# A change to a kernel

A Trainium2 kernel in Tile for eight cores. Each change is traced through the code before it is run; then its result is given, and at the end why.

## The inputs

From the reference program:

~~~python
D_MODEL = 1024
BATCH = 1
SEQ = 1024
DEPTH = 2
GRID_W = 64
CTX_LEN = 256
HEAD_DIM = 64
NA_HEADS = 6
NA_DIM = NA_HEADS * HEAD_DIM
NA_ROWS = 8
NA_COLS = 16
NA_QBLOCK = 16
NA_KSPAN = 32
HG_HEADS = 6
HG_DK = 64
HG_DV = 64
HG_DIM = HG_HEADS * HG_DV
HG_CHUNK = 64
CONV_DIM = 256
CONV_WIDTH = 3
MIX_DIM = NA_DIM + HG_DIM + CONV_DIM
N_EXPERTS = 16
EXPERT_DIM = 512
EC_CAPACITY_FACTOR = 2
ROPE_BASE = 10000.0
NORM_EPS = 1e-6
N_MOD = 6
kernel_name = 'hybrid_na_hgrn2_shortconv_ecmoe_dit'
_drawn_inputs = setup_float32
def setup_float32(seed: int = 0) -> dict:
    key = jax.random.key(0)
    ks = jax.random.split(key, 20)
    nrm = jax.random.normal
    d = D_MODEL
    in_cols = sum(_in_sizes())
    return {
        'x': nrm(ks[0], (BATCH, SEQ, d), jnp.float32),
        'c': nrm(ks[1], (BATCH, d), jnp.float32),
        'ctx': nrm(ks[2], (BATCH, CTX_LEN, d), jnp.float32),
        'c_ctx': nrm(ks[3], (d,), jnp.float32),
        'w_mod': nrm(ks[4], (DEPTH, d, N_MOD * d), jnp.float32) * (0.5 * d ** -0.5),
        'b_mod': 0.02 * nrm(ks[5], (DEPTH, N_MOD * d), jnp.float32),
        'norm1_w': 1.0 + 0.1 * nrm(ks[6], (DEPTH, d), jnp.float32),
        'w_in': nrm(ks[7], (DEPTH, d, in_cols), jnp.float32) * d ** -0.5,
        'na_q_norm': 1.0 + 0.1 * nrm(ks[8], (DEPTH, HEAD_DIM), jnp.float32),
        'na_k_norm': 1.0 + 0.1 * nrm(ks[9], (DEPTH, HEAD_DIM), jnp.float32),
        'na_rpb': 0.5 * nrm(ks[10], (DEPTH, NA_HEADS, 2 * NA_ROWS - 1, 2 * NA_COLS - 1), jnp.float32),
        'hg_lb_logits': nrm(ks[11], (2, DEPTH, HG_HEADS * HG_DK), jnp.float32),
        'hg_norm': 1.0 + 0.1 * nrm(ks[12], (DEPTH, HG_DV), jnp.float32),
        'conv_w': nrm(ks[13], (DEPTH, CONV_WIDTH, CONV_DIM), jnp.float32) * CONV_WIDTH ** -0.5,
        'w_out': nrm(ks[14], (DEPTH, MIX_DIM, d), jnp.float32) * MIX_DIM ** -0.5,
        'norm2_w': 1.0 + 0.1 * nrm(ks[15], (DEPTH, d), jnp.float32),
        'w_router': nrm(ks[16], (DEPTH, d, N_EXPERTS), jnp.float32) * d ** -0.5,
        'w_exp_gate': nrm(ks[17], (DEPTH, N_EXPERTS, d, EXPERT_DIM), jnp.float32) * d ** -0.5,
        'w_exp_up': nrm(ks[18], (DEPTH, N_EXPERTS, d, EXPERT_DIM), jnp.float32) * d ** -0.5,
        'w_exp_down': nrm(ks[19], (DEPTH, N_EXPERTS, EXPERT_DIM, d), jnp.float32) * EXPERT_DIM ** -0.5,
    }
def setup_float32(seed=0):
    import zlib
    import numpy as np
    out = dict(_drawn_inputs(seed))
    spreads = {}
    factors = {'ctx': 2.939, 'na_q_norm': 8.0, 'na_k_norm': 8.0, 'na_rpb': 6.267, 'hg_norm': 3.305}
    for name, (base, spread) in spreads.items():
        noise = np.random.default_rng([zlib.crc32(name.encode()), seed]).standard_normal(out[name].shape)
        drawn = base * np.exp(spread * noise) if base else spread * noise
        out[name] = jnp.asarray(drawn.astype(out[name].dtype))
    for name, factor in factors.items():
        out[name] = (out[name] * factor).astype(out[name].dtype)
    return out
def setup_inputs():
    return {k: jnp.asarray(v).astype(jnp.bfloat16) for k, v in setup_float32(0).items()}
~~~

## The kernel

This version passes the check below. Parts that the changes do not touch are left out, as marked.

~~~python
import numpy as np
# ... lines 2 to 7 stand in the diff
ALU = mybir.AluOpType
AX = mybir.AxisListType
G8 = [list(range(8))]
T, C, TC = 128, 32, 160
RB = 4
RSPLIT = 3
NEG = -1e30
FMIN = float(np.exp(-9.0))
def input_shard_spec():
    a = ("core_a", "core_b", "hbm")
    return {
        "x": (None, a, None),
        "ctx": (None, a, None),
        "w_mod": (None, None, a),
        "b_mod": (None, a),
        "w_exp_gate": (None, a, None, None),
        "w_exp_up": (None, a, None, None),
        "w_exp_down": (None, a, None, None),
    }
def _tables():
    t = {}
    eye = np.eye(128, dtype=np.float32)
    rot = np.zeros((128, 128), np.float32)
    for m in range(128):
        hb, i = divmod(m, 64)
        blk, j = divmod(i, 16)
        src = hb * 64 + (blk ^ 1) * 16 + j
        rot[src, m] = -1.0 if blk % 2 == 0 else 1.0
    bones = np.kron(np.eye(2), np.ones((64, 64))).astype(np.float32) / 64.0
    mk = np.zeros((128, 2, 128), np.float32)
    s = np.arange(128)
    same = (s[:, None] // 32) == (s[None, :] // 32)
    mk[:, 0] = same & (s[:, None] <= s[None, :])
    mk[:, 1] = same & (s[:, None] >= s[None, :])
    iota = np.tile(np.arange(128, dtype=np.float32), (128, 1))
    thr = np.where(s[None, :] < s[:, None], -1e-37, 0.0).astype(np.float32)
    sel = (s[:, None] % 32 == np.arange(32)[None, :]).astype(np.float32)
    flip = 8.0 * np.kron(np.eye(2), np.eye(64)[::-1]).astype(np.float32)
    t["cbf"] = np.concatenate([eye, bones, mk.reshape(128, -1), flip, sel], axis=1).astype(ml_dtypes.bfloat16)
    t["cb2"] = np.concatenate([iota, thr], axis=1).astype(ml_dtypes.bfloat16)
    cnt = np.tile(128.0 * (7 - np.arange(8, dtype=np.float32)), (128, 1))
    t["cf"] = np.concatenate([eye, rot, cnt], axis=1)
    inv = 10000.0 ** (-np.arange(16, dtype=np.float32) / 16.0)
    pc = np.zeros((8, 128, 320 + 192), np.float32)
    nam = np.full((8, 128, 10, 64), NEG, np.float32)
    for c in range(8):
        tok = np.arange(c * 128, c * 128 + 128)
        ar = (tok // 64).astype(np.float32)[:, None] * inv
        ac = (tok % 64).astype(np.float32)[:, None] * inv
        ang = np.concatenate([ar, ar, ac, ac], axis=-1).astype(np.float32)
        cs, sn = np.cos(ang).T, np.sin(ang).T
        pc[c, :, 0:128] = np.concatenate([cs, cs], 0)
        pc[c, :, 128:160] = 1.0
        pc[c, :, 160:288] = np.concatenate([sn, sn], 0)
        sm = np.zeros((2, 6, 16), np.float32)
        sm[0, 0:3, 0:8] = 1
        sm[0, 0:3, 8:8 + c] = 1
        sm[0, 3:6, 8:16] = 1
        sm[0, 3:6, c + 1:8] = 1
        sm[1, 0:3, 0:c] = 1
        sm[1, 3:6, 8 + c + 1:16] = 1
        pc[c, :, 320:] = sm.reshape(1, -1)
        kb = min(max(c - 2, 0), 3)
        for q in range(128):
            r, col = 2 * c + q // 64, q % 64
            rs = min(max(r - 4, 0), 8)
            w0 = min(max(col - 8, 0), 48)
            for j in range(10):
                if rs <= 2 * kb + j < rs + 8:
                    nam[c, q, j, w0:w0 + 16] = 0
    t["pc"] = pc
    t["nam"] = nam.reshape(8, 128, 640).astype(ml_dtypes.bfloat16)
    return t
def kernel(tc, ins, outs):
    nc = tc.nc
    V, S, Gp, PE = nc.vector, nc.scalar, nc.gpsimd, nc.tensor
    tabs = {k: nc.inline_tensor(v, name="tab_" + k) for k, v in _tables().items()}
    pid = nc.partition_id()
    kb = (0xFE40 >> (pid * 2)) % 4
    def exch(items):
        with tc.collective(replica_groups=G8, shared_outs=[it[0] for it in items], sems=len(items)) as cc:
            incs = []
            for sem, (o, i, kind, pat) in zip(cc.sems, items):
                incs.append(cc.remote_dma_broadcast_einops(o, i, remote_sem=sem, **{kind: pat}))
            for sem, inc, it in zip(cc.sems, incs, items):
                cc.wait_inc(sem, inc, acquire=[it[0]])
    from contextlib import ExitStack
    es = ExitStack()
    with es:
# ... lines 97 to 130 left out
        x_c = cp.tile([32, 1024], F32, name="x_c")
# ... lines 132 to 154 left out
        rel1 = (0x02444468 >> (pid * 4)) % 16
# ... lines 156 to 160 left out
        def rstd_(out, in_, scale):
            V.tensor_scalar(out, in_, scale, 1e-6, ALU.mult, ALU.add)
            return Gp.tensor_tensor(out, out, nhalf[0:out.shape[0]].to_broadcast(list(out.shape)), ALU.pow)
# ... lines 164 to 179 left out
        def load_win(l, gate=None, i0=0, i1=10, out=None):
            v_ = ins["w_in"][l].rearrange("(p k) n -> p k n", k=8)
            out = {} if out is None else out
            for i, ci in list(enumerate(WORD))[i0:i1]:
# ... lines 184 to 188 left out
        def adaln(l, wms, bm, mm):
# ... lines 190 to 195 left out
            exch([(modd[l][:].rearrange("a (r n) -> a r n", r=8), mm, "repeat", "R a n -> S a R n")])
        ET = mybir.EngineType
# ... lines 198 to 205 left out
        ss0 = cp.tile([128, 2], F32, name="ss0")
        bm0, mm0 = xbs[0:2, 2, 0:768], xn2[0:2, 1, 0:768]
        with ExitStack() as stk:
            cc0 = stk.enter_context(tc.collective(replica_groups=G8, shared_outs=[modd[0][:].rearrange("a (r n) -> a r n", r=8)], sems=1))
            stk.enter_context(tc.manual_schedule(engines={ET.SP, ET.Activation, ET.DVE, ET.Pool, ET.PE}))
# ... lines 211 to 221 left out
            for n, nm in enumerate(("norm1_w", "norm2_w")):
# ... lines 223 to 233 left out
            for n, nm in enumerate(("na_q_norm", "na_k_norm")):
# ... lines 235 to 246 left out
            V.tensor_copy(x_c[:], xcb)
            S.activation(xn0[:], x_l[:], AF.Square, accum_out=ss0[:, 0:1])
            S.activation(xn0c, x_c[:], AF.Square, accum_out=ss0[0:32, 1:2])
            rstd_(ss0[:, 0:1], ss0[:, 0:1], 1.0 / 1024)
            rstd_(ss0[0:32, 1:2], ss0[0:32, 1:2], 1.0 / 1024)
# ... lines 252 to 255 left out
            V.tensor_scalar(xn0[:], x_l[:], ss0[:, 0:1], None, ALU.mult)
            V.tensor_scalar(xn0c, x_c[:], ss0[0:32, 1:2], None, ALU.mult)
            V.tensor_tensor(mm0.rearrange("p (h f) -> p h f", h=2), pm[0:2].rearrange("p (h f) -> p h f", h=2)[:, :, 0:384], bm0.rearrange("p (h f) -> p h f", h=2), ALU.add)
            (sem,) = cc0.sems
            mo_ = modd[0][:].rearrange("a (r n) -> a r n", r=8)
            cc0.wait_inc(sem, cc0.remote_dma_broadcast_einops(mo_, mm0, remote_sem=sem, repeat="R a n -> S a R n"), acquire=[mo_])
            load_mc(0, nc.sync)
            nc.sync.dma_start(out=cbf[:], in_=tabs["cbf"][:])
            nc.sync.dma_start(out=pcs[:], in_=tabs["pc"][bass.ds(pid, 1)].rearrange("a p f -> (a p) f"))
# ... lines 265 to 284 left out
        for l in range(2):
# ... lines 286 to 300 left out
            def router_bp():
# ... lines 302 to 304 left out
                S.activation(brow[:, 0:nv], plb[:, 0:16 * nv].rearrange("p (v e) -> p v e", v=nv), AF.Copy, scale=-2.0)
            def router_x(v, np_, xt, xnb, xT):
                for kk in range(2):
# ... lines 308 to 314 left out
                    else:
                        S.activation(dst, src, AF.Copy)
                        S.activation(xnb[:], xt[:], AF.Square, accum_out=rst2[0:np_, v:v + 1])
                return rstd_(rst2[0:np_, v:v + 1], rst2[0:np_, v:v + 1], 1.0 / 1024)
            def router_l(v, np_, xt, xnb, af, xT):
# ... lines 320 to 326 left out
                S.activation(af[:], af[:], AF.Exp, bias=mxr[0:np_, 0:1], accum_out=mxr[0:np_, 1:2])
# ... lines 328 to 342 left out
            with tc.sbuf_pool(name="ap%d" % l, bufs=1, reuse_waits="tile") as ap:
# ... lines 344 to 364 left out
                manual = tc.manual_schedule(engines={ET.SP, ET.Activation, ET.DVE, ET.Pool, ET.PE})
# ... lines 366 to 373 left out
                attn = tc.collective(replica_groups=G8, shared_outs=[laall[:].rearrange("p r d g -> p r (d g)"), kall[:], kct[:], vcd[:], vall[:], kvall[0][:].rearrange("p r d v -> p r (d v)"), kvall[1][:].rearrange("p r d v -> p r (d v)"), zrcv[:]] + ([] if last else [mo1]), sems=8 if last else 9)
                with ExitStack() as stk:
                    cc = stk.enter_context(attn)
                    stk.enter_context(manual)
                    sems = list(cc.sems)
                    def exch_(items):
                        for o, i, kind, pat in items:
                            sem = sems.pop(0)
                            inc = cc.remote_dma_broadcast_einops(o, i, remote_sem=sem, **{kind: pat})
                            cc.wait_inc(sem, inc, acquire=[o])
                    hT = ap.tile([128, 8, 160], BF, name="hT", tag="hT")
                    layer_params()
                    if l == 0:
                        nc.sync.dma_start(out=nam[:], in_=tabs["nam"][bass.ds(pid, 1)].rearrange("a p f -> (a p) f"))
# ... lines 388 to 437 left out
                    def qk_proj(n, ci):
                        p = b1()
                        pfeat(ci, p)
                        S.activation(qkf[:, 2 * n], p[:, 0:480], AF.Copy)
                        S.activation(sq[:, 480 * n:480 * n + 480], p[:, 0:480], AF.Square)
# ... lines 443 to 491 left out
                    S.activation(v_l[:], pl[:, 0:384], AF.Copy)
                    S.activation(v_c[:], pc_[0:32, 0:384], AF.Copy)
                    exch_([
                        (laall[:].rearrange("p r d g -> p r (d g)"), lam[:].rearrange("p d g -> p (d g)"), "repeat", "R p f -> S p R f"),
                        (kall[:], qkT[:, 3:6, 0:128], "repeat", "R p b t -> S p b (R t)"),
                        (kct[:], qkT[:, 3:6, 128:160], "repeat", "R p b t -> S p b (R t)"),
                        (vcd[:], v_c[:], "repeat", "R p f -> S (R p) f"),
                        (vall[:], v_l[:], "repeat", "R p f -> S p R f"),
# ... lines 500 to 502 left out
                    S.activation(i_l[:], pl[:, 0:384], AF.Copy)
                    S.activation(i_c[:], pc_[0:32, 0:384], AF.Copy)
# ... lines 505 to 513 left out
                    S.activation(kc[:], ptc[0:32], AF.Copy)
# ... lines 515 to 517 left out
                    for g_, (kx, ix) in enumerate(((kl, i_l), (kc, i_c))):
# ... lines 519 to 523 left out
                    S.activation(summ[:, 1].rearrange("p d v -> p (d v)"), pkc[:, 512:896], AF.Copy)
                    exch_([
                        (kvall[0][:].rearrange("p r d v -> p r (d v)"), summ[:, 0].rearrange("p d v -> p (d v)"), "repeat", "R p f -> S p R f"),
                        (kvall[1][:].rearrange("p r d v -> p r (d v)"), summ[:, 1].rearrange("p d v -> p (d v)"), "repeat", "R p f -> S p R f"),
# ... lines 528 to 530 left out
                    S.activation(ee[:, 480:960], xi[:, 480:960], AF.Copy)
                    ph = b1()
                    pfeat(3, ph)
                    S.activation(hq[:], ph[:, 0:480], AF.Copy, scale=0.125)
# ... lines 535 to 626 left out
                    def na_r(h):
# ... lines 628 to 632 left out
                        S.activation(pb[:], sp[:, 0:896], AF.Exp, scale=0.125, bias=nm[:], accum_out=sums[:, h:h + 1])
                        pbs[h] = pb
                    pts = {}
                    def na_t(h, on_v):
# ... lines 637 to 643 left out
                        else:
                            S.activation(pt[:], ptp[:], AF.Copy)
# ... lines 646 to 655 left out
                    def ctx_s():
# ... lines 657 to 670 left out
                        for g_ in range(2):
                            S.activation(pb[:, g_], sp[:, 256 * g_:256 * g_ + 256], AF.Exp, scale=0.125, bias=nm[:, g_:g_ + 1], accum_out=sm[:, g_:g_ + 1])
# ... lines 673 to 738 left out
                    S.activation(u_s[:].rearrange("p b t -> p (b t)"), cps[1][:, 160:480], AF.Copy)
                    S.activation(bg[:].rearrange("p b t -> p (b t)"), cps[0][:, 0:320], AF.Copy)
# ... lines 741 to 747 left out
                    for i, col in enumerate((1, 128, 131, 162)):
                        V.tensor_copy(zs[:, :, i], zp[:, :, col])
                    exch_([(zrcv[:], zs[:].rearrange("p b i -> p (b i)"), "repeat", "R p f -> S p R f")])
# ... lines 751 to 815 left out
                    S.activation(klb[:], ptl[:], AF.Copy)
                    na_t(3, False)
                    na_a(5)
                    for d2 in range(3):
# ... lines 820 to 824 left out
                        S.activation(kv[:, 2 * d2:2 * d2 + 2].rearrange("p d c v -> p (d c v)"), pkv[:], AF.Copy)
# ... lines 826 to 870 left out
                    V.tensor_copy(zsel[:], zed[:, bass.ds(pid, 3)].rearrange("p r (b i) -> p r b i", b=2))
                    for i, (col, sl_, e_) in enumerate(((0, 0, 1), (129, 2, 0), (130, 0, 3), (163, 2, 2))):
# ... lines 873 to 883 left out
                    def gla_stats(np_, p):
# ... lines 885 to 887 left out
                        for hh in range(2):
                            S.activation(yv[:, hh], p[hh][0:np_, 0:192].rearrange("p (h v) -> p h v", h=3), AF.Square)
                        ms = ap.tile([128, 6], F32, name="ms", tag="ms", bufs=2)
                        V.tensor_reduce(ms[0:np_], y2, AX.X, ALU.add)
                        rstd_(ms[0:np_], ms[0:np_], 1.0 / 64)
# ... lines 893 to 917 left out
                    if not last:
                        sc_c = ap.tile([128, 6, 64], BF, name="sc1", tag="vct")
                        S.activation(sc_c[:].rearrange("p d v -> p (d v)"), pst1[:, 0:384], AF.Copy)
                    sc_l = ap.tile([128, 6, 64], BF, name="sc0", tag="v_l")
                    S.activation(sc_l[:].rearrange("p d v -> p (d v)"), pst[:, 0:384], AF.Copy)
# ... lines 923 to 942 left out
                    S.activation(mixT[:, 0:3], ptm[:, 0:3, 0:128], AF.Copy)
# ... lines 944 to 950 left out
                    S.activation(mixT[:, 3], ptm[:, 3, 0:128], AF.Copy)
# ... lines 952 to 970 left out
                    if not last:
                        exch_([(mo1, mm_, "repeat", "R a n -> S a R n")])
# ... lines 973 to 978 left out
                    if not last:
# ... lines 980 to 983 left out
                        S.activation(mixTc[:, 0:6], ptm2[:], AF.Copy)
                tc.hold_ready_signals(G8, hold.ins)
            with tc.sbuf_pool(name="ep%d" % l, bufs=1, reuse_waits="tile") as ap:
# ... lines 987 to 996 left out
                with ExitStack() as stk:
                    cc = stk.enter_context(tc.collective(replica_groups=G8, shared_outs=souts, sems=len(souts)))
                    stk.enter_context(tc.manual_schedule(engines={ET.SP, ET.Activation, ET.DVE, ET.Pool, ET.PE}))
                    sems = list(cc.sems)
                    def exch_(o, i, kind, pat):
                        sem = sems.pop(0)
                        inc = cc.remote_dma_broadcast_einops(o, i, remote_sem=sem, **{kind: pat})
                        cc.wait_inc(sem, inc, acquire=[o])
                    exch_(aw0[:], af0[:].rearrange("p (s e) -> p s e", s=8), "rearrange", "R p S e -> S p R e")
                    exch_(xall[:], xnb0[:], "repeat", "R p f -> S p R f")
# ... lines 1007 to 1033 left out
                    def rank_j(row, aw, rk, e, j, nj, lt, on_pool=False):
                        col = aw[:, j, e:e + 1]
                        jd = ap.tile([128, 128], BF, name="jd", tag="jd", bufs=2)
                        V.scalar_tensor_tensor(jd[:], row[:, 128 * j:128 * j + 128], col, thr, ALU.subtract, ALU.is_gt, accum_out=rk[:, 0, e, j:j + 1])
                        if j < nj - 1:
                            m_, o_ = 128 * (nj - 1 - j), loff(nj, j)
                            lj = lt[:, e, o_:o_ + m_]
                            if not on_pool:
                                V.tensor_scalar(lj, row[:, 128 * j + 128:nj * 128], col, 0.0, ALU.is_le, ALU.add, accum_out=rk[:, 1, e, j:j + 1])
                            else:
                                js = ap.tile([128, 512], BF, name="js", tag="js", bufs=2)
                                S.activation(js[:, 0:m_], lj, AF.Copy, accum_out=rk[:, 1, e, j:j + 1])
# ... lines 1046 to 1060 left out
                    if not last:
                        xct = ap.tile([32, 1024], F32, name="xct", tag="xcall")
                        def ctx_out(i):
# ... lines 1064 to 1067 left out
                            S.activation(xct[:, n0:n1], po2[0:32, 0:n1 - n0], AF.Copy)
# ... lines 1069 to 1097 left out
                    S.activation(rs16[:, 0, 0:512], prw[0][0][:], AF.Copy)
                    V.tensor_copy(rs16[:, 0, 512:1024], prw[0][1][:])
                    for hf in (1, 0):
                        S.activation(rs16[:, 1, 512 * hf:512 * hf + 512], prw[1][0][:, 512 * hf:512 * hf + 512], AF.Copy)
# ... lines 1102 to 1115 left out
                    if not last:
                        for eng, xs in ((Gp, slice(0, 512)), (V, slice(512, 1024))):
                            eng.tensor_tensor(xct[:, xs], xct[:, xs], grc[:, xs], ALU.mult)
                            eng.tensor_tensor(x_c[:, xs], x_c[:, xs], xct[:, xs], ALU.add)
                    rank_p(1, 3)
                    rank_oh(0, 8, rk0, prk0, oh0, 128)
                    if not last:
# ... lines 1123 to 1125 left out
                        router_x(1, 32, x_c, xnb1, xT1)
# ... lines 1127 to 1130 left out
                    if not last:
                        router_l(1, 32, x_c, xnb1, af1, xT1)
                        exch_(acd[:], af1[:].rearrange("p (s e) -> p s e", s=8), "rearrange", "R p S e -> S (R p) e")
                        exch_(xcd[:], xnb1[:], "repeat", "R p f -> S (R p) f")
# ... lines 1135 to 1150 left out
                    if not last:
# ... lines 1152 to 1160 left out
                        S.activation(rsc[:], prc[:], AF.Copy)
# ... lines 1162 to 1191 left out
                    def slot_major(v, e, nj, oh, cap):
# ... lines 1193 to 1199 left out
                        else:
                            S.activation(gts[v][0:cap, e], pg[0:cap], AF.Copy)
# ... lines 1202 to 1217 left out
                    def ffn_up(e):
                        for f2 in range(2):
                            pgu = b2()
                            for i, w in enumerate(ex[e]):
# ... lines 1222 to 1231 left out
                    def ffn_down(e):
                        for v, cap in reversed(vs):
                            ye = ap.tile([128, 1024], BF, name="ye%d_%d" % (v, e))
                            for hf in range(2):
# ... lines 1236 to 1239 left out
                                    V.tensor_scalar(ye[0:cap, 512 * hf:512 * hf + 512], py[0:cap, 0:512], vl[v][0:cap, e:e + 1], None, ALU.mult)
                                else:
                                    S.activation(ye[0:cap, 512 * hf:512 * hf + 512], py[0:cap, 0:512], AF.Copy, scale=vl[v][0:cap, e:e + 1])
                            ys[v].append(ye)
                    ffn_up(0)
                    gate_vals(0, 8, oh0, 128)
                    if not last:
                        vl[1] = ap.tile([128, 2], F32, name="vl1")
                        gate_vals(1, 2, oh1, 32)
                    ffn_up(1)
                    slot_major(0, 0, 8, oh0, 128)
                    if not last:
                        slot_major(1, 0, 2, oh1, 32)
                    ffn_down(0)
                    slot_major(0, 1, 8, oh0, 128)
                    if not last:
                        slot_major(1, 1, 2, oh1, 32)
                    ffn_down(1)
                    if not last:
                        late_params()
                NQ, QW = 4, 256
                yrcv = ap.tile([128, NQ, 8, QW], BF, name="yrcv", tag="big")
                ysnd = ap.tile([128, 8, 1024], BF, name="ysnd", tag="ysnd")
                souts = [yrcv[:, q] for q in range(NQ)]
                if not last:
                    ycs = ap.tile([128, 2, 1024], BF, name="ycs", tag="xcall")
                    ycd = nc.dram_tensor("ycd%d" % l, [256, 1024], BF)
                    ycg = nc.dram_tensor("ycg%d" % l, [256, 1024], BF)
                    ycr = ap.tile([128, 2, 1024], BF, name="ycr", tag="wd")
                    souts.append(ycg[:])
                else:
                    xf = ap.tile([128, NQ, 8, QW], BF, name="xf", tag="wd")
                    souts += [xf[:, q] for q in range(NQ)]
                with ExitStack() as stk:
                    cc = stk.enter_context(tc.collective(replica_groups=G8, shared_outs=souts, sems=len(souts)))
                    stk.enter_context(tc.manual_schedule(engines={ET.SP, ET.Activation, ET.DVE, ET.Pool, ET.PE}))
                    sems = list(cc.sems)
                    halves = [slice(0, 512), slice(512, 1024)]
                    quarts = [slice(QW * q, QW * q + QW) for q in range(NQ)]
                    if not last:
                        for j in range(2):
                            for hf, hs in enumerate(halves):
                                py = b1()
                                for e in range(2):
                                    PE.matmul(py[:], lhsT=gts[1][0:32, e, j], rhs=ys[1][e][0:32, hs], start=(e == 0), stop=(e == 1))
                                if hf:
                                    V.tensor_copy(ycs[:, j, hs], py[:])
                                else:
                                    S.activation(ycs[:, j, hs], py[:], AF.Copy)
                        nc.sync.dma_start(out=ycd[:].rearrange("(j p) f -> p j f", p=128), in_=ycs[:])
                    for q, qs in enumerate(quarts):
                        for j2 in range(4):
                            py = b1()
                            for jj in range(2):
                                for e in range(2):
                                    PE.matmul(py[:, QW * jj:QW * jj + QW], lhsT=gts[0][:, e, 2 * j2 + jj], rhs=ys[0][e][:, qs], start=(e == 0), stop=(e == 1), skip_group_check=True)
                            dst, src = ysnd[:, 2 * j2:2 * j2 + 2, qs], py[:].rearrange("p (j f) -> p j f", j=2)
                            if j2 % 2:
                                V.tensor_copy(dst, src)
                            else:
                                S.activation(dst, src, AF.Copy)
                        if q == 1 and not last:
                            exch_(ycg[:], ycd[:], "rearrange", "R (S p) f -> S (R p) f")
                            nc.sync.dma_start(out=ycr[:], in_=ycg[:].rearrange("(j p) f -> p j f", p=128))
                        exch_(yrcv[:, q], ysnd[:, :, qs], "rearrange", "R p S f -> S p R f")
                    def combine(np_, lhsT, srcs, gt, cs):
                        n = cs.stop - cs.start
                        pr_ = b1()
                        for i, src in enumerate(srcs):
                            PE.matmul(pr_[0:np_, 0:n], lhsT=lhsT, rhs=src, start=(i == 0), stop=(i == len(srcs) - 1))
                        tm = ap.tile([128, 512], F32, name="tm", tag="tm", bufs=2)
                        V.tensor_tensor(tm[0:np_, 0:n], pr_[0:np_, 0:n], gt[0:np_, cs], ALU.mult)
                        return tm[0:np_, 0:n]
                    if last:
                        xo = ap.tile([128, 1024], BF, name="xo")
                    else:
                        xn1 = xp.tile([128, 1024], F32, name="xn1", tag="wu0")
                        xn1c = xp.tile([32, 1024], F32, name="xn1c", tag="wu1")
                        ssq = cp.tile([128, NQ], F32, name="ssq")
                    def ctx_combine():
# ... lines 1320 to 1345 stand in the diff
~~~

## The check

Each version is built for the chip and then run in the instruction-level simulator with its race detector on. The run must end, and the outputs must be finite and agree with the reference within bounds. A version can fail by a data race, a semaphore race, a deadlock, NaN or inf, wrong values, a read of memory that it has not written, or a refusal by the build. The simulator fills memory that was never written with NaN and refuses most reads of bytes that still belong to an earlier tile. Tile gives a tile its slot at its first write; tiles of one tag take their slots in the order in which the code first writes them, while other ready work may be reordered; a deadlock over slots is found when the kernel is built. The race detector takes semaphore waits and drains, with what follows from them, as order. Queue order serves between TensorE's matmuls and transposes, except in the row-tile case below; on another engine it does not order a compute instruction's write after an earlier compute instruction's read, whatever the distance. It also counts as data races, when nothing orders them, two engines on one PSUM bank and 32-partition quadrant, reads included; two matmuls from different row tiles of one tiling mode into one bank and quadrant; and two Pool instructions in which different Q7 cores both read or both write the same 16 partitions, the cores being counted from each operand's start partition. A wait on an engine's compute instruction covers its earlier compute instructions. Most reads of SBUF or PSUM bytes last written under another tensor's name are refused, padding included.

## Change 1, to the kernel above

~~~diff
--- before.py
+++ after.py
@@ -2,6 +2,8 @@
 import ml_dtypes
 import concourse.bass as bass
 from concourse import mybir
+from concourse.libnrt import PhysicalAddress
+from concourse.replica_groups import get_dma_mask_from_physical, logical_to_physical_core_id
 BF = mybir.dt.bfloat16
 F32 = mybir.dt.float32
 AF = mybir.ActivationFunctionType
@@ -1320,26 +1322,37 @@
                         for hs in halves:
                             tm = combine(32, stack, [ycr[:, i, hs] for i in range(2)], grc, hs)
                             V.tensor_tensor(x_c[:, hs], x_c[:, hs], tm, ALU.add)
-                        S.activation(xn1c[:], x_c[:], AF.Square, accum_out=ss0[0:32, 1:2])
-                        rstd_(ss0[0:32, 1:2], ss0[0:32, 1:2], 1.0 / 1024)
-                        V.tensor_scalar(xn1c[:], x_c[:], ss0[0:32, 1:2], None, ALU.mult)
                     for q, qs in enumerate(quarts):
                         if q == 3 and not last:
                             ctx_combine()
                         tm = combine(128, identb, [yrcv[:, q, r] for r in range(8)], gr, qs)
                         if last:
                             V.tensor_tensor(xo[:, qs], x_l[:, qs], tm, ALU.add)
-                            exch_(xf[:, q], xo[:, qs], "repeat", "R p f -> S p R f")
+                            S.activation(xf[:, q, 0], xo[:, qs], AF.Copy)
                         else:
                             V.tensor_tensor(x_l[:, qs], x_l[:, qs], tm, ALU.add)
                             S.activation(xn1[:, qs], x_l[:, qs], AF.Square, accum_out=ssq[:, q:q + 1])
                     if not last:
+                        S.activation(xn1c[:], x_c[:], AF.Square, accum_out=ss0[0:32, 1:2])
                         V.tensor_reduce(ss0[:, 0:1], ssq[:], AX.X, ALU.add)
                         rstd_(ss0[:, 0:1], ss0[:, 0:1], 1.0 / 1024)
                         V.tensor_scalar(xn1[:], x_l[:], ss0[:, 0:1], None, ALU.mult)
+                        rstd_(ss0[0:32, 1:2], ss0[0:32, 1:2], 1.0 / 1024)
+                        V.tensor_scalar(xn1c[:], x_c[:], ss0[0:32, 1:2], None, ALU.mult)
                         xn0, xn0c = xn1, xn1c
                     if not last:
                         load_win(1, None, RB, 10, wins[1])
+                    if last:
+                        for arm in tc.SwitchCoreId([ET.Pool]):
+                            me = arm.logical % 8
+                            at_ = [logical_to_physical_core_id(arm.logical - me + r, arm.node_id_4) for r in range(8)]
+                            mask = [get_dma_mask_from_physical(p, at_[0]) for p in at_]
+                            root = PhysicalAddress.from_phys(at_[0], node_id=arm.node_id_4)
+                            for q, qs in enumerate(quarts):
+                                if me:
+                                    cc.remote_dma(xf[:, q, me], xo[:, qs], remote_sem=sems[q], pid=root.pnc, routing_id=root.rid, dma_engine_mask=mask[me])
+                                else:
+                                    cc.wait_inc(sems[q], sum(m.bit_count() for m in mask[1:]), acquire=[xf[:, q]])
                 if last:
                     for q, qs in enumerate(quarts):
                         nc.sync.dma_start(out=outs[0][0].rearrange("(r p) f -> p r f", p=128)[:, :, qs], in_=xf[:, q])
~~~

### Trace

1. Hunks in order.
 - Imports: `PhysicalAddress`, `get_dma_mask_from_physical`, `logical_to_physical_core_id`. No buffer is touched.
 - `ctx_combine`: three lines leave it (the Square into `xn1c` with `ss0[0:32, 1:2]`, the `rstd_`, the scaling).
 - Quarter loop, last layer: `exch_(xf[:, q], xo[:, qs], "repeat", ...)` becomes `S.activation(xf[:, q, 0], xo[:, qs], AF.Copy)`.
 - After the loop, layer 0: the three lines return, interleaved with the `ss0[:, 0:1]` work.
 - After `load_win`, last layer: a `SwitchCoreId` on Pool. It sends `xo` quarters into `xf[:, q, me]` of one root core, or waits there on `sems[q]`.
 - The output DMA from `xf[:, q]` is unchanged context.

2. Moved context norm: is `x_c` complete and `ss0` safe? `ctx_combine()` is called at q == 3 and updates `x_c[:, hs]` for both halves on VectorE. The Square now follows the whole loop, so it comes after that. `xn1c` has 32 partitions and 1024 F32, and it is the Square's output before the scaling overwrites it, as it was before.
 The statistics use column 1, partitions 0 to 31, while `V.tensor_reduce(ss0[:, 0:1], ssq[:], ...)` uses column 0, so the bytes are disjoint. The Pool `rstd_` of column 0 and that of column 1 touch different columns too. Each ACT to DVE to Pool to DVE chain is a plain tile dependency, and Tile makes its semaphores from the access history. `ctx_combine` keeps a body, the `halves` loop.

3. Is the tag order of `xn1` and `xn1c` changed? They carry tags "wu0" and "wu1". `xn1` is first written at q = 0 and `xn1c` was first written at q = 3; now it is written after q = 3. No tile between them in the printed lines uses "wu1". `load_win(1, None, RB, 10, wins[1])` stays after both. `xn0, xn0c = xn1, xn1c` still follows the final scalings. This place holds.

4. Semaphore count in the last layer. `souts` has 4 entries `yrcv[:, q]` and 4 entries `xf[:, q]`, so `sems=8`. In the `quarts` loop each `exch_(yrcv[:, q], ...)` pops one. The `q == 1 and not last` exchange does not run in this layer. Four are popped and four remain, so `sems[0]` to `sems[3]` name one unused semaphore per quarter. `exch_` pops from the name `sems`, which this stack rebinds with `sems = list(cc.sems)`, so the list is the live one. No two quarters share a semaphore.

5. Does the root's wait match its senders? For core 3, `me` = 3: `at_` lists the eight physical cores of the group, `mask[3]` is derived for `at_[3]` and the root, and each of 4 quarters is sent with that mask. On the root, `me` = 0, and the wait is for `sum(m.bit_count() for m in mask[1:])`, the seven senders' engine counts. If each engine in a mask gives one increment, every sender must finish before the wait passes. The DMA page has completion counted by participating engine, which fits; the handling of `dma_engine_mask` is not printed. The wait on the full sum cannot be met by a subset of the seven, since each sender adds only its own mask's count to that quarter's semaphore.

6. Could the wait stop the ring? The root only waits; the seven others only send. No sender waits for the root in these arms, and the root's own Pool sends of `yrcv` come earlier. Quarter 0's wait needs quarter 0's sends, which each sender issues first. No cycle appears.

7. Are the operands of the new activation legal and ordered? `xo[:, qs]` is [128, 256] BF in SBUF. `xf[:, q, 0]` is [128, 256] BF in SBUF, since `xf` is `[128, NQ, 8, QW]`. ScalarE may read and write SBUF. VectorE writes `xo[:, qs]` first, which is a tracked dependency. On the root, remote writes go to r = 1 to 7 and ACT writes r = 0, so the bytes do not meet. On the other seven cores slot 0 is also written, by their own rows.

8. Who writes `xf` on every core before the output DMA? The read is:
 `nc.sync.dma_start(out=outs[0][0]...[:, :, qs], in_=xf[:, q])`
 It stands under `if last:` only, outside the `SwitchCoreId` loop, with no core test. So all eight cores run it, and each trip reads `xf[:, q, 0..7]`: 128 partitions by 8 by 256 elements.
 Root, q = 0: slot 0 comes from ACT, slots 1 to 7 from remote DMAs, with `acquire=[xf[:, q]]` after the count. All eight are written; q = 3 is the same.
 Core 3, q = 0: slot 0 comes from its ACT. Its `remote_dma` names `xf[:, 0, 3]` as the destination with `pid=root.pnc`, so the bytes land on the root and not in its own `xf`. Slots 1 to 7 receive nothing on this core. The arm has no wait and no acquire either. For q = 1, 2 and 3 the result repeats: 7 of 8 slots have no writer.

9. Does anything else fill slots 1 to 7 off the root? The old "repeat" broadcast delivered every core's quarter to every core, and its `cc.wait_inc(..., acquire=[o])` went with it. `shared_outs` names the regions but is not a store of data. No memset of `xf` is printed, and its first writes are those of steps 7 and 8. `xf` has tag "wd", a name shared with `ycr` in the other layer; by the tag it reuses storage whose earlier user in this layer stands among omitted lines. If that slot was used, its bytes still belong to the earlier tile; if not, they were never written or belong to a tile of an earlier pool. Either state makes the read a faulty one.

10. Could the reader be spared off the root? The DMA's Python condition `last` is the same for all cores, and `pid` appears nowhere in it. Even if only the root's output were compared, the simulator would still execute the DMA on cores 1 to 7, and the read itself is refused. Nothing printed closes this.

11. Weighing. The context norm move, the semaphore indices and the ACT copy hold as printed. The remote addressing and mask counts rest on calls whose bodies are not printed, so a refusal there is possible but not shown. The unguarded output DMA is met on every schedule: seven cores read seven eighths of each `xf[:, q]` that no instruction filled. The forecast is a read of unwritten bytes or of an earlier tile's bytes, found when a non-root core runs the output DMA. NaN in the output or a late mismatch would only be a later form of the same fault.

Verdict before the run: it reads memory that it has not written, or goes out of bounds (chance of passing: 17 in 100).

### Result

The version read memory that it had not written, or went out of bounds.

~~~text
concourse.bass_interp.WorkerFailure: Worker process crashed during simulation: 2 (exit code 1), 3 (exit code 1), 4 (exit code 1), 5 (exit code 1), 6 (exit code 1), 7 (exit code 1), 8 (exit code 1)
Worker 2 raised RuntimeError: Attempt to read data for sbuf tensor xf_4108 (id: 433) accessed memory that's potentially conflicting with
- wdt_3532 (line 1013, id: 391)
(The other workers' errors are in this exception's `raised`, and on stderr.)
~~~

## Trying a fix

Steps 8 to 10 found it. Workers 2 to 8 are cores 1 to 7; worker 2's refused `xf_4108` is the tile read by the unguarded output DMA, its unfilled bytes still `wdt_3532`'s, likely an earlier "wd" tenant. Only core 0 gathers, so only its arm should store.

~~~diff
--- before.py
+++ after.py
@@ -1344,5 +1344,5 @@
                         load_win(1, None, RB, 10, wins[1])
                     if last:
-                        for arm in tc.SwitchCoreId([ET.Pool]):
+                        for arm in tc.SwitchCoreId([ET.Pool, ET.SP]):
                             me = arm.logical % 8
                             at_ = [logical_to_physical_core_id(arm.logical - me + r, arm.node_id_4) for r in range(8)]
@@ -1354,5 +1354,3 @@
                                 else:
                                     cc.wait_inc(sems[q], sum(m.bit_count() for m in mask[1:]), acquire=[xf[:, q]])
-                if last:
-                    for q, qs in enumerate(quarts):
-                        nc.sync.dma_start(out=outs[0][0].rearrange("(r p) f -> p r f", p=128)[:, :, qs], in_=xf[:, q])
+                                    nc.sync.dma_start(out=outs[0][0].rearrange("(r p) f -> p r f", p=128)[:, :, qs], in_=xf[:, q])
~~~

Only the root reads `xf` now, each quarter after its count and after ScalarE's slot 0, so no core reads unfilled slots. Cores 1 to 7 leave their outputs unwritten, which fails if the check compares them. The mask totals were never reached by the first run's verdict, and SP now takes part in the switch. A pass is somewhat more likely than not. Chance of passing: 60 in 100.

The patched version passed the check.

The pass confirms that cores 1 to 7 need no output DMA for this check, and that the root's count and slots suffice there; the patched version was not run on a chip. The patch cures the fault by moving the reader into the arm that gathers. It gives up any stored output on those seven cores. The added `ET.SP` and the moved DMA were tested only together.

## Why change 1 failed

The stated check decides it: most reads of bytes that still belong to an earlier tile are refused, and so was this one. Before the change, the "repeat" exchange had each of the eight senders fill its slot of every core's `xf`, and its `acquire` made the output DMA wait for them.

On a chip the seven cores would store stale bytes to their `outs[0]`. Whether those outputs are used is not printed, so harm there is unclear.

The trace in hindsight. The forecast was right. Step 8 decided it: on core 3 "7 of 8 slots have no writer". Step 6 is false in "The root only waits": `cc.wait_inc` by default executes nothing and holds no engine; it declares the count, and the root's later reads of `xf[:, q]` wait for it. Its no-cycle finding does not depend on that. Step 1's "or waits there on `sems[q]`" is false in the same way.

Step 9's doubt, an earlier tile or never written, is settled for worker 2 as an earlier tile. Step 11's possible build refusal did not occur, since the build reached simulation. Step 5's count rested on an unprinted mask meaning; the first run did not settle it, but the patched version passes with the same `cc.wait_inc` line.

To carry over. When a broadcast to all cores becomes a gather to one root, list every later reader of the receive buffer and check, on a non-root core, which of its slots that core itself still receives or writes; a reader left outside any core test meets the rest unfilled.
